# A change to a kernel

A Trainium2 kernel in Tile for eight cores. Each change is traced through the code before it is run; then its result is given, and at the end why.

## The inputs

From the reference program:

~~~python
D_MODEL = 1024
BATCH = 1
SEQ = 256
DEPTH = 2
N_MIXERS = 2
HEAD_DIM = 64
N_HEADS = D_MODEL // HEAD_DIM
ATTN_WIDTH = N_HEADS * HEAD_DIM
ROPE_THETA = 10000.0
NORM_EPS = 1e-6
NSA_KV_HEADS = 2
NSA_GROUP = N_HEADS // NSA_KV_HEADS
NSA_KV_WIDTH = NSA_KV_HEADS * HEAD_DIM
NSA_BRANCHES = 3
CMP_LEN = 32
CMP_STRIDE = 16
CMP_HIDDEN = 256
SLC_LEN = 64
SLC_TOP = 16
WIN_LEN = 512
NSA_IN = ATTN_WIDTH + 6 * NSA_KV_WIDTH + ATTN_WIDTH + NSA_BRANCHES * N_HEADS
SLC_Q_BLOCK = 32
WIN_Q_BLOCK = 128
DIL_PATTERNS = ((128, 1), (512, 4), (2048, 16))
DIL_GROUP_HEADS = (N_HEADS - 2 * (N_HEADS // 3), N_HEADS // 3, N_HEADS // 3)
DIL_IN = 4 * ATTN_WIDTH
DIL_Q_BLOCK = 32
kernel_name = "hybrid_nsa_dilated_adaln_trunk"
_drawn_inputs = setup_float32
def setup_float32(seed: int = 0) -> dict:
    key = jax.random.key(0)
    ks = jax.random.split(key, 16)
    n_a = len(range(0, DEPTH, N_MIXERS))
    n_b = len(range(1, DEPTH, N_MIXERS))
    D = D_MODEL
    def nrm(k, shape, s):
        return jax.random.normal(k, shape, jnp.float32) * s
    return {
        "x": nrm(ks[0], (BATCH, SEQ, D), 1.0),
        "c": nrm(ks[1], (BATCH, D), 1.0),
        "norm_g": 1.0 + nrm(ks[2], (DEPTH, D), 0.05),
        "ada_w": nrm(ks[3], (DEPTH, D, 3 * D), 0.5 * D ** -0.5),
        "ada_b": nrm(ks[4], (DEPTH, 3 * D), 0.02),
        "nsa_w_in": nrm(ks[5], (n_a, D, NSA_IN), D ** -0.5),
        "nsa_pe_k": nrm(ks[6], (n_a, CMP_LEN, HEAD_DIM), 0.1),
        "nsa_pe_v": nrm(ks[7], (n_a, CMP_LEN, HEAD_DIM), 0.1),
        "nsa_ck_w1": nrm(ks[8], (n_a, CMP_LEN * HEAD_DIM, CMP_HIDDEN), (CMP_LEN * HEAD_DIM) ** -0.5),
        "nsa_ck_w2": nrm(ks[9], (n_a, CMP_HIDDEN, HEAD_DIM), CMP_HIDDEN ** -0.5),
        "nsa_cv_w1": nrm(ks[10], (n_a, CMP_LEN * HEAD_DIM, CMP_HIDDEN), (CMP_LEN * HEAD_DIM) ** -0.5),
        "nsa_cv_w2": nrm(ks[11], (n_a, CMP_HIDDEN, HEAD_DIM), CMP_HIDDEN ** -0.5),
        "nsa_w_out": nrm(ks[12], (n_a, ATTN_WIDTH, D), ATTN_WIDTH ** -0.5),
        "dil_w_in": nrm(ks[13], (n_b, D, DIL_IN), D ** -0.5),
        "dil_w_out": nrm(ks[14], (n_b, ATTN_WIDTH, D), ATTN_WIDTH ** -0.5),
        "final_g": 1.0 + nrm(ks[15], (D,), 0.05),
    }
def setup_float32(seed=0):
    import zlib
    import numpy as np
    out = dict(_drawn_inputs(seed))
    spreads = {}
    factors = {'norm_g': 5.12,
     'ada_b': 4.402,
     'nsa_pe_k': 8.0,
     'nsa_pe_v': 8.0,
     'nsa_ck_w1': 4.085,
     'nsa_ck_w2': 4.026}
    for name, (base, spread) in spreads.items():
        noise = np.random.default_rng([zlib.crc32(name.encode()), seed]).standard_normal(out[name].shape)
        drawn = base * np.exp(spread * noise) if base else spread * noise
        out[name] = jnp.asarray(drawn.astype(out[name].dtype))
    for name, factor in factors.items():
        out[name] = (out[name] * factor).astype(out[name].dtype)
    return out
def setup_inputs():
    return {k: jnp.asarray(v).astype(jnp.bfloat16) for k, v in setup_float32(0).items()}
~~~

## The kernel

This version passes the check below. Parts that the changes do not touch are left out, as marked.

~~~python
import numpy as np
import ml_dtypes
import concourse.bass as bass
from concourse import mybir
BF = mybir.dt.bfloat16
FH = mybir.dt.float16
F32 = mybir.dt.float32
FR = mybir.dt.float32r
ACT = mybir.ActivationFunctionType
ALU = mybir.AluOpType
AX = mybir.AxisListType
GROUPS = [list(range(8))]
BIG = -1.0e30
ALL8 = ("core_a", "core_b", "hbm")
IN4 = ("core_b", "hbm")
def input_shard_spec():
    return {
        "ada_w": (None, None, ALL8),
        "ada_b": (None, ALL8),
        "nsa_ck_w1": (None, IN4, None),
        "nsa_cv_w1": (None, IN4, None),
        "nsa_pe_k": (None, IN4, None),
        "nsa_pe_v": (None, IN4, None),
    }
def _bf(a):
    return np.ascontiguousarray(np.asarray(a, np.float32).astype(ml_dtypes.bfloat16))
def _consts():
# ... lines 28 to 30 left out
    inv = 10000.0 ** (-np.arange(half, dtype=np.float64) / half)
    ang = np.arange(256)[None, :] * inv[:, None]
    bm = (p[:, None] % 32 == p[None, :] % 32).astype(np.float32) / 1024.0
    q = p[:, None]
    k = p[None, :]
    caus = np.where(k <= q, 0.0, BIG)
    causT = caus.T
    cmpm = np.zeros((128, 2, 2, 15), np.float32)
    for t in range(2):
        ok = (16 * np.arange(15) + 31)[None, :] <= (t * 128 + p)[:, None]
        cmpm[:, 0, t] = np.where(ok, 0.0, BIG)
        cmpm[:, 1, t] = ok[:, 0:1]
# ... lines 43 to 49 left out
    f32c = cmpm.reshape(128, 60).astype(np.float32)
    selb = np.zeros((8, 2, 128), np.float32)
    for b in range(2):
        for m in range(128):
            selb[2 * (m // 32) + b, b, m] = 1.0
    smalls = np.zeros((6, 1024), np.float32)
    for i in range(4):
# ... lines 57 to 68 left out
    for core in range(8):
        for h in range(2):
            win, dil = pat[grp[2 * core + h]]
            d = np.arange(256)[:, None] - np.arange(256)[None, :]
            m = np.where((d >= 0) & (d <= win) & (d % dil == 0), 0.0, BIG)
            masks[core, :, h] = np.concatenate([m[:128, :128], m[128:, :128], m[128:, 128:]], 1)
    return dict(
        f32c=f32c,
        csc=_bf(csc),
        bfc=_bf(np.concatenate([ident, caus, causT, bm], 1)),
        selb=selb.reshape(8, 256),
        smalls=_bf(smalls),
        repj=repj,
        corec=_bf(masks.reshape(8, 128, 768)),
    )
def kernel(tc, ins, outs):
    nc = tc.nc
    V, S, P, T, SP = nc.vector, nc.scalar, nc.gpsimd, nc.tensor, nc.sync
    dr = {k: nc.inline_tensor(v, name="c_" + k) for k, v in _consts().items()}
    with tc.sbuf_pool(name="sb", bufs=1) as sb, tc.psum_pool(name="ps", bufs=8) as ps, tc.manual_schedule():
        def tl(name, shape, dt=F32):
            return sb.tile(shape, dt, name=name)
        def bank(name, shape, dt=F32):
            return ps.tile(shape, dt, name=name, tag="bank")
        def hold(dst, src):
            V.tensor_copy(dst, src)
# ... lines 95 to 97 left out
        def open_hub(outs_):
            hub.outs = outs_
            hub.cm = tc.collective(replica_groups=GROUPS, shared_outs=outs_, sems=len(outs_))
            hub.cc = hub.cm.__enter__()
            hub.n = 0
        def send(dst, src, **kw):
            k = hub.n
            hub.n += 1
            inc = hub.cc.remote_dma_broadcast_einops(dst, src, remote_sem=hub.cc.sems[k], **kw)
            return k, inc, dst
        def recv(tok):
            k, inc, dst = tok
            hub.cc.wait_inc(hub.cc.sems[k], inc, acquire=[dst])
        AGP = dict(repeat="R p f -> S p R f")
        A2A = dict(rearrange="R p S f -> S p R f")
        def mm(out, lhsT, rhs, start, stop, **kw):
            T.matmul(out, lhsT, rhs, start=start, stop=stop, skip_group_check=True, **kw)
# ... lines 115 to 130 left out
        smalls = tl("smalls", [128, 1024], BF)
        selb = tl("selb", [8, 2, 128])
        rcn = tl("rcn", [32, 144])
        repj = tl("repj", [32, 128], FR)
        cn = rcn[:, 128:144]
        wo0 = tl("wo0", [128, 8, 128], BF)
# ... lines 137 to 142 left out
        S.dma_start(out=rowc[:], in_=ins["c"][0].rearrange("(c p) -> c p", p=128))
        S.dma_start(out=bfc[:, 0:128], in_=dr["bfc"][:, 0:128])
        def load_ada(l, h0, h1):
            for hh in range(h0, h1):
                SP.dma_start(out=ada[:, l, 2 * hh:2 * hh + 2, :],
                             in_=ins["ada_w"][l, 256 * hh:256 * hh + 256, :].rearrange("(c p) n -> p c n", p=128))
        def cols(off, n):
            return w_in[:, bass.ds(off, n)].rearrange("(c p) n -> p c n", p=128)
# ... lines 151 to 173 left out
        def loads_wz():
            SP.dma_start(out=f32c[:], in_=dr["f32c"][:, :])
            for i in range(2):
                SP.dma_start(out=wv[:, 4 * i:4 * i + 4, 134:262],
                             in_=cols(pid * 128 + 1792, 128)[:, 4 * i:4 * i + 4, :])
        wdl = ins["dil_w_in"][0].rearrange("(c p) (k n) -> p c k n", p=128, k=4)
        def load_wd(ids):
            for i in ids:
                for c in range(0, 8, 4):
                    SP.dma_start(out=wd[:, c:c + 4, i, :], in_=wdl[:, c:c + 4, i, bass.ds(pid * 128, 128)])
        wsrc = ins["nsa_w_out"][0].rearrange("(c p) n -> p c n", p=128)
        def load_wo0(i):
            SP.dma_start(out=wo0[:, 4 * i:4 * i + 4, :], in_=wsrc[:, 4 * i:4 * i + 4, bass.ds(pid * 128, 128)])
        def loads_w2():
            load_ada(1, 0, 4)
            load_wo0(0)
            load_wo0(1)
            SP.dma_start(out=smalls[0:6, :], in_=dr["smalls"][:, :])
            SP.dma_start(out=selb[:], in_=dr["selb"][:, :].rearrange("p (a b) -> p a b", a=2))
            load_wd((1,))
        def loads_w3():
            load_wd((2,))
            SP.dma_start(out=corec[:], in_=dr["corec"][bass.ds(pid, 1), :, :].rearrange("a p n -> (a p) n"))
            load_wd((3,))
            SP.dma_start(out=rcn[:], in_=dr["repj"][:, :])
            src = ins["dil_w_out"][0].rearrange("(c p) n -> p c n", p=128)
            for c in range(8):
                SP.dma_start(out=wo1[:, c, :], in_=src[:, c, :])
            for j in range(4):
                SP.dma_start(out=fgb[32 * j:32 * j + 32, :],
                             in_=ins["final_g"][256 * j:256 * j + 256].unsqueeze(0).to_broadcast([32, 256]))
# ... lines 205 to 218 left out
        xr = tl("xr", [128, 8, 32])
        ozr1 = tl("ozr1", [128, 8, 32], FH)
        ozs1 = tl("ozs1", [128, 8, 64], FH)
        evo = tl("evo", [128, 8, 256], BF)
        open_hub([modall[0][:], evp[:], modall[1][:], ozr[:, 0], ozr[:, 1], evh[:, 0], evh[:, 1], evs[:],
                  xr[:], ozs1[:], ozr1[:], evo[0:32], evo[32:64], evo[64:96], evo[96:128]])
        fz = tl("fz", [128, 512], BF)
        V.memset(fz[:], 0.0)
        nfill = [0]
        def fill(n, w=512):
            nfill[0] += 1
            f = bank("fill%d" % nfill[0], [128, 512])
            for _ in range(n):
                mm(f[:, 0:w], fz[:, 0:128], fz[:, 0:w], True, True)
# ... lines 233 to 249 left out
        V.memset(vaug[:, :, :, 64:65], 1.0)
        vaug1 = tl("vaug1", [128, 2, 2, 65], FH)
        V.memset(vaug1[:, :, :, 64:65], 1.0)
        onesh = tl("onesh", [128, 64], FH)
        V.memset(onesh[:], 1.0)
# ... lines 255 to 261 left out
        V.tensor_copy(e2h[:], e2b[:])
        oz5 = tl("oz5", [128, 2, 32], FH)
        V.memset(oz5[:], 0.0)
        nmT1 = tl("nmT1", [128, 256], BF)
        P.memset(smalls[:], 0.0)
        P.memset(nmT1[:], 0.0)
        idf = tl("idf", [128, 128])
        perm = tl("perm", [128, 128])
        pv4 = perm[:].rearrange("p (a b c) -> p a b c", a=2, b=2)
# ... lines 271 to 273 left out
        junk2 = tl("junk2", [128, 1024])
        fill(5)
        colps = bank("colps", [128, 32], BF)
        T.transpose(colps[:, 0:8], rowc[:, :], idb[0:8, 0:8])
# ... lines 278 to 286 left out
        V.tensor_copy(cols_sb[:, 0:8], colps[:, 0:8])
        S.activation(th[:], cT, ACT.Tanh, scale=0.5)
        for i in range(2):
            S.dma_start(out=wks[:, :, i, :], in_=cols((pidS // 4) * 64 + (1024 + 256 * (i + 1)), 64))
        V.scalar_tensor_tensor(junk2[:, 0:448], x_sb[:, 1, 576:1024], 1.0, x_sb[:, 1, 576:1024], ALU.mult, ALU.mult,
                               accum_out=ss[:, 2:3])
        V.scalar_tensor_tensor(sc32[:], th[:], 1.0, cT, ALU.add, ALU.mult)
        V.tensor_add(ss[:, 1:2], ss[:, 1:2], ss[:, 2:3])
        V.tensor_scalar(sc[:, :, 0], sc32[:], 0.5, None, ALU.mult)
        ms = tl("ms", [128, 2])
        V.tensor_scalar(ms[:], ss[:, 0:2], 1.0 / 1024.0, 1e-6, ALU.mult, ALU.add)
        V.scalar_tensor_tensor(sc[:, :, 1], sc32[:], 0.5, sc[:, :, 0], ALU.mult, ALU.subtract)
        rstd = tl("rstd", [128, 2])
        P.tensor_tensor(rstd[:], ms[:], nhalf[:], ALU.pow)
        P.tensor_copy(idf[:], idb)
        P.tensor_copy(wkc[0:1, 0, 0, 0:1], idf[0:1, 0:1])
        for b in range(2):
            P.tensor_copy(pv4[:, :, b, :], iv4[:, :, 1 - b, :])
        idfr = tl("idfr", [128, 128], FR)
        idh = tl("idh", [128, 128], FH)
        V.tensor_copy(idh[:], idb)
        A = [tl("A0", [128, 8]), tl("A1", [128, 8])]
        fl = [m[:].rearrange("p r j -> p (r j)") for m in modall]
        m3 = [tl("m30", [128, 3]), tl("m31", [128, 3])]
        def mod_mm(l, c0=0, c1=8, mp=None):
            if mp is None:
                mp = bank("mp%d" % l, [128, 3, 2])
                for j in range(3):
                    mm(mp[:, j, 0:1], rowb[:], idb[0:6, 3 * l + j:3 * l + j + 1], j == 0, False)
            for c in range(c0, c1):
                for j in range(3):
                    mm(mp[:, j, :], ada[:, l, c, 128 * j:128 * j + 128], sc[:, c, :], False, c == 7)
            return mp
        def mod_sum(l, mp):
            V.tensor_reduce(m3[l][:], mp[:], axis=AX.X, op=ALU.add)
        def mod_ag(l):
            recv(send(modall[l][:], m3[l][:], **AGP))
        def mod_a(l):
            V.scalar_tensor_tensor(A[l][:], fl[l][:, 8:16], 1.0, gT[:, l, :], ALU.add, ALU.mult)
        fill(2)
        xo = bank("xo", [128, 256])
        for t in range(2):
# ... lines 329 to 331 left out
        for t in range(2):
            V.tensor_scalar(dg[:, t, 0, :], idb, rstd[:, t:t + 1], None, ALU.mult)
        mp0 = mod_mm(0)
        V.scalar_tensor_tensor(dg[:, 0, 1, :], idb, rstd[:, 0:1], dg[:, 0, 0, :], ALU.mult, ALU.subtract)
# ... lines 336 to 341 left out
        hhi = tl("hhi", [128, 8, 256], FH)
        hf = tl("hf", [128, 8, 256], FR)
        wkcf = tl("wkcf", [128, 8, 128], FR)
        wksf = tl("wksf", [128, 8, 128], FR)
        wqf = tl("wqf", [128, 8, 128], FR)
        for i in range(4):
            P.tensor_copy(wksf[:, 2 * i:2 * i + 2], wks[:, 2 * i:2 * i + 2].rearrange("p c a b -> p c (a b)"))
# ... lines 349 to 361 left out
        for c in order:
            if (c // 2) % 2:
                V.tensor_scalar(hf[:, c, :], xhs[c], A[0][:, c:c + 1], fl[0][:, c:c + 1], ALU.mult, ALU.add)
            else:
                S.activation(hf[:, c, :], xhs[c], ACT.Identity, bias=fl[0][:, c:c + 1], scale=A[0][:, c:c + 1])
        S.activation(cs_sb[:], cs_ps[:], ACT.Copy)
        pkc = bank("pkc", [128, 256])
        pks = bank("pks", [128, 256])
        pq = bank("pq", [128, 256])
        def cseq(o):
            return (order[0], order[-1]) if o is pks else (0, 7)
        def proj(o, w, c):
            mm(o[:], w[:, c, :], hf[:, c, :], c == cseq(o)[0], c == cseq(o)[1])
# ... lines 375 to 378 left out
        x32 = tl("x32", [128, 2, 256])
        rr = tl("rr", [128, 2, 256], FR)
        ta = tl("ta", [128, 2, 256])
        tb = tl("tb", [128, 2, 256])
        kx = tl("kx", [128, 256], FR)
        sw = [bank("sw0", [128, 256]), bank("sw1", [128, 256])]
        for c in order:
            proj(pks, wksf, c)
        S.activation(x32[:, 0, :], pks[:], ACT.Copy)
        for i in range(2, 4):
            V.tensor_copy(wkcf[:, 2 * i:2 * i + 2], wkc[:, 2 * i:2 * i + 2].rearrange("p c a b -> p c (a b)"))
        for c in order[0:3]:
            V.tensor_copy(hhi[:, c, :], hf[:, c, :])
        S.activation(wqf[:, 4:6], wq[:, 4:6], ACT.Copy)
        V.tensor_copy(wqf[:, 6:8], wq[:, 6:8])
        for c in range(8):
            proj(pkc, wkcf, c)
        pet_ps = bank("pet_ps", [128, 8], BF)
        S.activation(kcs[:, 0, 0:232], pkc[:, bass.ds((pidS % 4) * 8, 232)], ACT.Copy)
        V.tensor_tensor(ta[:, 0, :], x32[:, 0, :], cosT, ALU.mult)
        V.tensor_tensor(kcs[:, 1, 0:232], pkc[:, bass.ds((pidV % 4) * 8, 232)], kcs[:, 0, 0:232], ALU.subtract)
        for c in order[3:6]:
            V.tensor_copy(hhi[:, c, :], hf[:, c, :])
        xres = tl("xres", [128, 256])
        S.activation(xres[:], xo[:], ACT.Copy)
        for c in range(8):
            proj(pq, wqf, c)
        mm(sw[0][:], perm[:], x32[:, 0, :], True, True)
        T.transpose(pet_ps[:], pe[:], idb[0:8, 0:8])
        S.activation(x32[:, 1, :], pq[:], ACT.Copy, scale=0.125)
        V.tensor_tensor(tb[:, 0, :], sw[0][:], sinT, ALU.mult)
        V.tensor_copy(kcs[:, 0, 240:248], pet_ps[:])
        P.tensor_tensor(rr[:, 0, :], ta[:, 0, :], tb[:, 0, :], ALU.add)
        q32 = x32[:, 1, :]
        qr = rr[:, 1, :]
# ... lines 414 to 416 left out
        def compress(kv, l0, l1):
            r0 = 64 * kv
            for l in range(l0, l1):
                for ch in range(2):
                    mm(pre_ps[kv][:, ch], w1[r0:r0 + 64, l, 128 * ch:128 * ch + 128], prev[r0:r0 + 64, :, 0:16, l],
                       l == 0 and ch == 0, l == 7)
        part = tl("part", [128, 2, 2, 15])
        peb = tl("peb", [128, 2, 2])
        def comp_red(kv):
            V.tensor_reduce(part[:, kv], pre_ps[kv][:, :, :, 0:15].rearrange("p c a n -> p c n a"),
                            axis=AX.X, op=ALU.add)
            V.tensor_copy(peb[:, kv, :], pre_ps[kv][:, :, 0, 15])
        def kk(h, b):
            return kr if h == b else kx[:]
# ... lines 431 to 433 left out
        PT = {(t, h): tl("PT%d%d" % (t, h), [128, 2, t + 1, 128], FH) for t in range(2) for h in range(2)}
        ptp = {}
        def s_max(t, h):
            nk = 128 * (t + 1)
            s = sps[t, h] = bank("s%d%d" % (t, h), [128, 2, 256])
            hs = slice(64 * h, 64 * h + 64)
            for b in (h, 1 - h):
                mm(s[:, b, 0:nk], qr[hs, 128 * t:128 * t + 128], kk(h, b)[hs, 0:nk], (b == h), False)
            for b in range(2):
                mm(s[:, b, 128 * t:128 * t + 128], idb, caus, False, True)
            V.tensor_reduce(negm[:, t, 2 * h:2 * h + 2], s[:, :, 0:nk], axis=AX.X, op=ALU.max, negate=True)
        def p_exp(t, h):
            for b in range(2):
                S.activation(Ps[t, h][:, b, :], sps[t, h][:, b, 0:128 * (t + 1)], ACT.Exp,
                             bias=negm[:, t, 2 * h + b:2 * h + b + 1])
        def p_T(t, h):
            ptp[t, h] = bank("pt%d%d" % (t, h), [128, 2, t + 1, 128], FH)
            for b in range(2):
                for kb in range(t + 1):
                    T.transpose(ptp[t, h][:, b, kb, :], Ps[t, h][:, b, 128 * kb:128 * kb + 128], idh[:])
        def p_cp(t, h, act):
            if act:
                S.activation(PT[t, h][:], ptp[t, h][:], ACT.Copy)
            else:
                V.tensor_copy(PT[t, h][:], ptp[t, h][:])
# ... lines 459 to 462 left out
        def v_mm(t):
            for c in range(8):
                mm(pv[:, t, :], hhi[:, c, 128 * t:128 * t + 128], wv[:, c, 0:134], c == 0, c == 7)
# ... lines 466 to 468 left out
        compress(1, 0, 8)
        S.activation(kx[0:64, :], rr[64:128, 0, :], ACT.Copy)
        S.activation(kx[64:128, :], rr[0:64, 0, :], ACT.Copy)
        fill(3)
        V.tensor_tensor(tb[:, 1, :], sw[1][:], sinT, ALU.mult)
        V.tensor_tensor(rr[:, 1, :], ta[:, 1, :], tb[:, 1, :], ALU.add)
        comp_red(0)
        comp_red(1)
        V.tensor_tensor(part[:], part[:], peb[:].unsqueeze(3).to_broadcast([128, 2, 2, 15]), ALU.add)
        tk_evp = send(evp[:], part[:].rearrange("p a b c -> p (a b c)"), **AGP)
        hold(f32c[0:1, 0:1], part[0:1, 0, 0, 0:1])
# ... lines 480 to 486 left out
        for t in range(2):
            P.tensor_scalar(dgr0[:, t, :], idf[:], rstd[:, t:t + 1], None, ALU.mult)
        inv0 = tl("inv0", [128, 2])
        V.scalar_tensor_tensor(inv0[:], ms[:], 32.0, rstd[:], ALU.mult, ALU.mult)
# ... lines 491 to 499 left out
        hidh = tl("hidh", [128, 2, 2, 2, 15], FH)
        V.tensor_reduce(pre[:], evp[:, bass.ds((pidV // 4) * 4, 4), :].rearrange("p r f -> p f r"), axis=AX.X, op=ALU.add)
        p_exp(1, 0)
        S.activation(pth[:], pre[:], ACT.Tanh, scale=0.5)
        s_max(1, 1)
        V.scalar_tensor_tensor(hid32[:], pth[:], 1.0, pre[:], ALU.add, ALU.mult)
        hv = hid32[:].rearrange("p (a b c) -> p a b c", a=2, b=2)
        V.scalar_tensor_tensor(hidh[:, 0].rearrange("p a b c -> p (a b c)"), pth[:], 1.0, pre[:], ALU.add, ALU.mult)
        P.tensor_tensor(hidh[:, 1], hv, hidh[:, 0], ALU.subtract)
        s_max(0, 1)
# ... lines 510 to 514 left out
        p_T(0, 0)
        p_cp(1, 0, False)
        kc_ps = bank("kc_ps", [128, 16])
        n = 0
# ... lines 519 to 527 left out
        for h in range(2):
            V.tensor_scalar(kbd[64 * h:64 * h + 64, h, :], kc_ps[64 * h:64 * h + 64, 0:15], 0.5, None, ALU.mult)
        P.tensor_copy(idfr[:], idf[:])
        cmb = tl("cmb", [128, 2, 2, 15], BF)
        P.tensor_copy(cmb[:], cmpm[:, 0].unsqueeze(2).to_broadcast([128, 2, 2, 15]))
        p_cp(0, 0, True)
        for h in range(2):
            V.tensor_scalar(vbd[32 * h:32 * h + 15, 64 * h:64 * h + 64], vc_ps[32 * h:32 * h + 15, :], 0.5, None,
                            ALU.mult)
        v_mm(1)
        sc_ps = bank("sc_ps", [128, 2, 2, 15])
        for t in range(2):
            mm(sc_ps[:, t].rearrange("p h n -> p (h n)"), q32[:, 128 * t:128 * t + 128],
               kbd[:].rearrange("p h n -> p (h n)"), t == 0, False)
        mm(sc_ps[:].rearrange("p t h n -> p (t h n)"), idb, cmb[:].rearrange("p t h n -> p (t h n)"), False, True)
        p_T(1, 1)
        p_T(0, 1)
        S.activation(gtt[:], pv[:, :, 128:134], ACT.Tanh, scale=0.5)
        S.activation(vaug[:, :, :, 0:64], pv[:, :, 0:128].rearrange("p t (b d) -> p t b d", b=2), ACT.Copy)
        scm = tl("scm", [128, 2, 2, 15])
        mxc = tl("mxc", [128, 2, 2])
        denc = tl("denc", [128, 2, 2])
        V.tensor_reduce(mxc[:], sc_ps[:], axis=AX.X, op=ALU.max)
        V.tensor_scalar(gt[:], gtt[:], 0.5, 0.5, ALU.mult, ALU.add)
        V.tensor_tensor(scm[:], sc_ps[:], mxc[:].unsqueeze(3).to_broadcast([128, 2, 2, 15]), ALU.subtract)
        gtv = gt[:].rearrange("p t (h b) -> p t h b", h=2)
# ... lines 554 to 556 left out
        S.activation(scm[:], scm[:], ACT.Exp)
        p_cp(1, 1, False)
        zt = tl("zt", [128, 256])
        z32 = tl("z32", [128, 256])
        sz = tl("sz", [128, 256])
        ob = [bank("o0", [128, 4, 65]), bank("o1", [128, 4, 65])]
        def o_mm(t):
            for b in range(2):
                for h in range(2):
                    for kb in range(t + 1):
                        mm(ob[t][:, 2 * b + h, :], PT[t, h][:, b, kb, :], vaug[:, kb, b, :],
                           b == 0 and h == 0 and kb == 0, kb == t)
        for c in range(4):
            mm(pz[:], wv[:, c, 134:262], hhi[:, c, :], c == 0, c == 7)
# ... lines 571 to 584 left out
        def cf_rec(t):
            V.reciprocal(cf[:, t], ob[t][:, :, 64].rearrange("p (b h) -> p b h", h=2))
        def cf_mul(t):
            V.tensor_tensor(cf[:, t], cf[:, t], gtv[:, t, :, 1:3].rearrange("p h b -> p b h"), ALU.mult)
        def om_mul(t):
            V.tensor_tensor(om[:, t], ob[t][:, :, 0:64],
                            cf[:, t].rearrange("p b h -> p (b h)").unsqueeze(2).to_broadcast([128, 4, 64]), ALU.mult)
        cfc = tl("cfc", [128, 2, 2])
        cf_rec(0)
        V.tensor_reduce(denc[:], scm[:], axis=AX.X, op=ALU.add)
        cf_mul(0)
        V.reciprocal(cfc[:], denc[:])
# ... lines 597 to 600 left out
        om_mul(0)
        om_mul(1)
        S.activation(zt[:], pz[:], ACT.Tanh, scale=0.5)
        S.activation(z32[:], pz[:], ACT.Copy, scale=0.5)
        V.scalar_tensor_tensor(sz[:], zt[:], 1.0, z32[:], ALU.add, ALU.mult)
        fill(1)
        et_ps = bank("et_ps", [64, 2, 128], FH)
        for t in range(2):
            T.transpose(et_ps[:, t, :], ec[:, t].rearrange("p h n -> p (h n)"), idh[:])
        ecT = tl("ecT", [64, 256], FH)
        S.activation(ecT[:], et_ps[:].rearrange("p t q -> p (t q)"), ACT.Copy)
        ozps = [bank("ozp%d" % t, [128, 128]) for t in range(2)]
        for t in range(2):
            for b in range(2):
                mm(ozps[t][:], om[:, t, 2 * b:2 * b + 2, :].rearrange("p h d -> p (h d)"), idh[:], b == 0, False)
        for t in range(2):
            mm(ozps[t][:], vbd[:], ecT[:, 128 * t:128 * t + 128], False, True)
            V.tensor_tensor(ozT[:, t, :], ozps[t][:], sz[:, 128 * t:128 * t + 128], ALU.mult)
            toks.append(send(ozr[:, t], ozT[:, t, :], **AGP))
        mp1 = mod_mm(1)
        mod_sum(1, mp1)
        tk_m1 = send(modall[1][:], m3[1][:], **AGP)
        hold(wd[0:1, 0, 0, 0:1], ozT[0:1, 1, 0:1])
        load_wd((0,))
        rb0_ps = bank("rb0_ps", [128, 256])
        mm(rb0_ps[:], ones1[:], dgr0[:].rearrange("p t q -> p (t q)"), True, True)
        S.activation(rbc0[:], rb0_ps[:], ACT.Copy)
        recv(toks[0])
        recv(toks[1])
        recv(tk_m1)
        fill(1)
        yT = bank("yT", [128, 256])
        a1own = tl("a1own", [128, 1])
        bw_ps = bank("bw_ps", [128, 4, 2])
        bw = tl("bw", [128, 4])
        def bias_mm(ids, first):
            for i in ids:
                for c in range(8):
                    mm(bw_ps[:, i, :], wd[:, c, i, :], bhl[:, c, :], first and i == ids[0] and c == 0, c == 7)
        stp = bank("stp", [128, 2])
        toks = []
        bp_ps = bank("bp_ps", [128, 2])
        bp = tl("bp", [128, 2])
        gp = bank("gp", [8, 128])
        gb = bank("gb", [128, 2, 128])
        gs = tl("gs", [8, 128])
        gateb = tl("gateb", [128, 256])
        for t in range(2):
            ts = slice(128 * t, 128 * t + 128)
            for r in range(8):
                mm(yT[:, ts], wo0[:, r, :], ozr[:, t, r, :], r == 0, r == 7)
            V.scalar_tensor_tensor(xn[:, ts], yT[:, ts], gcol[:, 0:1], xres[:, ts], ALU.mult, ALU.add)
            if t == 0:
                V.scalar_tensor_tensor(a1own[:], fl[1][:, bass.ds(pidV + 8, 1)], 1.0, g1own[:], ALU.add, ALU.mult)
            V.scalar_tensor_tensor(hs2[:, ts], xn[:, ts], a1own[:, 0:1], rbc0[:, ts], ALU.mult, ALU.mult)
            S.activation(sq[:, ts], xn[:, ts], ACT.Square)
            if t == 0:
                T.transpose(gp[:], fl[1][:, 16:24], idf[:])
                S.activation(gs[:], gp[:], ACT.Copy)
                toks.append(send(evh[:, 0], hs2[:, ts], **AGP))
                bhl = tl("bhl", [128, 8, 2], BF)
                V.tensor_copy(bhl[:, :, 0], fl[1][:, 0:8])
                V.tensor_tensor(bhl[:, :, 1], fl[1][:, 0:8], bhl[:, :, 0], ALU.subtract)
        fill(2)
        for t in range(2):
            mm(stp[:, t:t + 1], sq[:, 128 * t:128 * t + 128], onec[:], True, True)
        V.tensor_scalar(st[:], stp[:], 128e-6, None, ALU.add)
        toks.append(send(evs[:], st[:], **AGP))
        toks.append(send(evh[:, 1], hs2[:, 128:256], **AGP))
        hold(wd[0:1, 0, 2, 0:1], st[0:1, 0:1])
        loads_w3()
        toks.append(send(xr[:], xn[:].rearrange("p (s f) -> p s f", s=8), **A2A))
        p1 = [bank("pq1", [128, 256]), bank("pk1", [128, 256])]
        bias_mm((0, 1), True)
        V.tensor_reduce(bw[:, 0:2], bw_ps[:, 0:2, :], axis=AX.X, op=ALU.add)
        V.tensor_scalar(bw[:, 0:1], bw[:, 0:1], 0.125, None, ALU.mult)
        recv(toks[0])
        recv(toks[1])
        def proj1(t, i):
            for c in range(8):
                mm(p1[i][:, 128 * t:128 * t + 128], wd[:, c, i, :], evh[:, t, c, :], c == 0, c == 7)
        proj1(0, 1)
        mm(bp_ps[:], perm[:], bw[:, 0:2], True, True)
        proj1(0, 0)
        ms1 = tl("ms1", [128, 2])
        V.tensor_reduce(ms1[:], evs[:].rearrange("p r t -> p t r"), axis=AX.X, op=ALU.add)
        V.tensor_copy(bp[:], bp_ps[:])
        rb1 = tl("rb1", [128, 2, 256], FR)
        rbt = tl("rbt", [128, 2, 256])
        V.tensor_scalar(rb1[:, 1, :], cosT, bw[:, 1:2], None, ALU.mult)
        rs1 = tl("rs1", [128, 2])
        P.tensor_tensor(rs1[:], ms1[:], nhalf[:], ALU.pow)
        dgr = tl("dgr", [128, 2, 128])
        for t in range(2):
            V.tensor_scalar(dgr[:, t, :], idf[:], rs1[:, t:t + 1], inv0[:, t:t + 1], ALU.mult, ALU.mult)
        V.scalar_tensor_tensor(rb1[:, 1, :], sinT, bp[:, 1:2], rb1[:, 1, :], ALU.mult, ALU.add)
        P.tensor_scalar(rbt[:, 0, :], cosT, bw[:, 0:1], None, ALU.mult)
        P.tensor_scalar(rbt[:, 1, :], sinT, bp[:, 0:1], None, ALU.mult)
        P.tensor_tensor(rb1[:, 0, :], rbt[:, 0, :], rbt[:, 1, :], ALU.add)
        rs1v = tl("rs1v", [128, 2])
        V.tensor_tensor(rs1v[:], rs1[:], inv0[:], ALU.mult)
        rb_ps = bank("rb_ps", [128, 256])
        pv1 = bank("pv1", [128, 2, 128])
        pz1 = bank("pz1", [128, 256])
        sw1 = [bank("sw10", [128, 256]), bank("sw11", [128, 256])]
        y32 = tl("y32", [128, 2, 256])
        ta1 = tl("ta1", [128, 2, 256], FR)
        tb1 = tl("tb1", [128, 2, 256], FR)
        recv(toks[2])
        recv(toks[3])
        proj1(1, 1)
        proj1(1, 0)
        qr1 = tl("qr1", [128, 256], FR)
        kr1 = tl("kr1", [128, 256], FR)
        rbc = tl("rbc", [128, 256])
        S.activation(y32[:, 1, :], p1[1][:], ACT.Copy)
        S.activation(y32[:, 0, :], p1[0][:], ACT.Copy, scale=0.125)
        mm(rb_ps[:], ones1[:], dgr[:].rearrange("p t q -> p (t q)"), True, True)
        mm(sw1[1][:], perm[:], y32[:, 1, :], True, True)
        mm(sw1[0][:], perm[:], y32[:, 0, :], True, True)
        for b in range(2):
            mm(gb[:, b, :], selb[:, b, :], gs[:], True, True)
        S.activation(gateb[:], gb[:].rearrange("p b n -> p (b n)"), ACT.Copy, scale=3.0)
        cosr = tl("cosr", [128, 256])
        sinr = tl("sinr", [128, 256])
        rrp = bank("rrp", [128, 2, 256])
        V.tensor_tensor(sinr[:], rb_ps[:], sinT, ALU.mult)
        V.tensor_tensor(cosr[:], rb_ps[:], cosT, ALU.mult)
        for i in (1, 0):
            V.tensor_tensor(tb1[:, i, :], sw1[i][:], sinr[:], ALU.mult)
            V.tensor_tensor(ta1[:, i, :], y32[:, i, :], cosr[:], ALU.mult)
        for k, x in enumerate((rb1, tb1, ta1)):
            mm(rrp[:, 1, :], idfr[:], x[:, 1, :], k == 0, k == 2)
        for k, x in enumerate((rb1, tb1)):
            mm(rrp[:, 0, :], idfr[:], x[:, 0, :], False, k == 1)
        S.activation(kr1[:], rrp[:, 1, :], ACT.Copy)
        S.activation(rbc[:], rb_ps[:], ACT.Copy)
        V.tensor_tensor(qr1[:], ta1[:, 0, :], rrp[:, 0, :], ALU.add)
        for c in range(8):
            mm(pv1[:, 0, :], evh[:, 0, c, :], wd[:, c, 2, :], c == 0, c == 7)
        for c in range(8):
            mm(pv1[:, 1, :], evh[:, 1, c, :], wd[:, c, 2, :], c == 0, c == 7)
        x1n = tl("x1n", [128, 256], FR)
        mk = corec[:].rearrange("p (h n) -> p h n", h=2)
        negm1 = tl("negm1", [128, 2, 2], BF)
        negf1 = tl("negf1", [128, 2, 2])
        Ps1 = tl("Ps1", [128, 2, 384], FH)
        Pd = tl("Pd", [128, 2, 384], FH)
        for h in range(2):
            hs = slice(64 * h, 64 * h + 64)
            s = bank("s1_%d" % h, [128, 384])
            mm(s[:, 0:128], qr1[hs, 0:128], kr1[hs, 0:128], True, False)
            mm(s[:, 128:384], qr1[hs, 128:256], kr1[hs, :], False, False)
            mm(s[:], idb, mk[:, h, :], False, True)
            V.tensor_reduce(negm1[:, 0, h:h + 1], s[:, 0:128], axis=AX.X, op=ALU.max, negate=True)
            V.tensor_reduce(negm1[:, 1, h:h + 1], s[:, 128:384], axis=AX.X, op=ALU.max, negate=True)
            V.tensor_copy(negf1[:, :, h:h + 1], negm1[:, :, h:h + 1])
            for t in range(2):
                cs1 = slice(0, 128) if t == 0 else slice(128, 384)
                S.activation(Ps1[:, h, cs1], s[:, cs1], ACT.Exp, bias=negf1[:, t, h:h + 1])
        for c in range(8):
            mm(pz1[:], wd[:, c, 3, :], evh[:, :, c, :], c == 0, c == 7)
        nm1_ps = bank("nm1_ps", [2, 2, 128], BF)
        for h in range(2):
            pt = bank("pt1_%d" % h, [128, 384], FH)
            for kb in range(3):
                T.transpose(pt[:, 128 * kb:128 * kb + 128], Ps1[:, h, 128 * kb:128 * kb + 128], idh[:])
            V.tensor_copy(Pd[:, h, :], pt[:])
            if h == 0:
                bias_mm((2, 3), False)
                for t in range(2):
                    T.transpose(nm1_ps[:, t, :], negm1[:, t, :], idb)
                S.activation(nmT1[0:2, :], nm1_ps[:].rearrange("p t q -> p (t q)"), ACT.Copy)
        for t in range(2):
            S.activation(vaug1[:, t, :, 0:64], pv1[:, t, :].rearrange("p (h d) -> p h d", h=2), ACT.Copy,
                         scale=rs1v[:, t:t + 1])
        V.tensor_reduce(bw[:, 2:4], bw_ps[:, 2:4, :], axis=AX.X, op=ALU.add)
        bzh = tl("bzh", [128, 1])
        V.tensor_scalar(bzh[:], bw[:, 3:4], 0.5, None, ALU.mult)
        zu = tl("zu", [128, 256])
        V.tensor_tensor(zu[:], pz1[:], rbc[:], ALU.mult)
        zt1 = tl("zt1", [128, 256])
        z321 = tl("z321", [128, 256])
        S.activation(zt1[:], zu[:], ACT.Tanh, scale=0.5, bias=bzh[:, 0:1])
        S.activation(z321[:], zu[:], ACT.Identity, scale=0.5, bias=bzh[:, 0:1])
        pay = tl("pay", [128, 8, 32], FH)
        pst = tl("pst", [128, 8, 64], FH)
        mr_ps = bank("mr_ps", [128, 256])
        mm(mr_ps[:], selm, nmT1[:], True, True)
        sz1 = tl("sz1", [128, 256])
        V.scalar_tensor_tensor(sz1[:], zt1[:], 1.0, z321[:], ALU.add, ALU.mult)
        S.activation(pst[:, :, 32:64].bitcast(BF), mr_ps[:].rearrange("p (s f) -> p s f", s=8), ACT.Copy)
        o1 = [bank("oA", [128, 2, 65]), bank("oB", [128, 2, 65])]
        dT = bank("dT", [128, 256])
        for t in range(2):
            for h in range(2):
                mm(o1[t][:, h, :], Pd[:, h, 128 * t:128 * t + 128], vaug1[:, 0, h, :], h == 0, t == 0)
                if t == 1:
                    mm(o1[t][:, h, :], Pd[:, h, 256:384], vaug1[:, 1, h, :], False, True)
        for h in range(2):
            hs = slice(64 * h, 64 * h + 64)
            mm(dT[hs, :], onesh[:], Pd[:, h, 0:256], True, False, tile_position=(0, 64 * h))
            mm(dT[hs, 128:256], onesh[:], Pd[:, h, 256:384], False, True, tile_position=(0, 64 * h))
        S.activation(pst[:, :, 0:32], dT[:].rearrange("p (s f) -> p s f", s=8), ACT.Copy)
        rd = tl("rd", [128, 2, 2])
        om1 = tl("om1", [128, 2, 2, 64], FH)
        for t in range(2):
            V.reciprocal(rd[:, t], o1[t][:, :, 64])
        for t in range(2):
            V.tensor_tensor(om1[:, t], o1[t][:, :, 0:64], rd[:, t].unsqueeze(2).to_broadcast([128, 2, 64]), ALU.mult)
        ozp1 = bank("ozq", [128, 256], FH)
        for t in range(2):
            T.transpose(ozp1[:, 128 * t:128 * t + 128], om1[:, t].rearrange("p h d -> p (h d)"), idh[:])
        xnat = bank("xnat", [128, 256])
        for r in range(8):
            j = r // 2
            mm(xnat[32 * j:32 * j + 32, 128 * (r % 2):128 * (r % 2) + 128], xr[:, r, :], idf[:], True, True,
               tile_position=(0, 32 * j))
        tk_st = send(ozs1[:], pst[:], **A2A)
        V.scalar_tensor_tensor(pay[:], ozp1[:].rearrange("p (s f) -> p s f", s=8), bw[:, 2:3],
                               sz1[:].rearrange("p (s f) -> p s f", s=8), ALU.add, ALU.mult)
        S.activation(x1n[:], xnat[:], ACT.Copy)
        bm = tl("bm", [128, 128], FR)
        P.tensor_copy(repj[:], rcn[:, 0:128])
        P.tensor_copy(bm[:], bfc[:, 384:512])
        fill(2)
        tk_oz = send(ozr1[:], pay[:], **A2A)
        recv(tk_st)
        recv(tk_oz)
        mn = bank("mn", [32, 2, 16])
        for r in range(8):
            mm(mn[:, 0, 2 * r:2 * r + 2], ozs1[:, r, 32:64].bitcast(BF), e2b[:], r == 0, True)
        for r in range(8):
            mm(mn[:, 1, 2 * r:2 * r + 2], ozs1[:, r, 0:32], e2h[:], False, True)
        mnb = tl("mnb", [32, 1])
        V.tensor_reduce(mnb[:], mn[:, 0, :], axis=AX.X, op=ALU.min)
        dcn = tl("dcn", [32, 16])
        V.tensor_tensor(dcn[:], mn[:, 1, :], cn, ALU.mult)
        ew = tl("ew", [32, 16])
        S.activation(ew[:], mn[:, 0, :], ACT.Exp, scale=-1.0, bias=mnb[:, 0:1])
        S.activation(warm[:, 1:2], ones1[:, 0:1], ACT.Sqrt)
        for i in range(2):
            V.tensor_copy(oz5[64 * i:64 * i + 64, i, :], ozr1[64 * i:64 * i + 64, 5, 0:32])
        y = [bank("y%d" % i, [128, 256]) for i in range(3)]
        lists = [[ozr1[:, r, 0:32] for r in range(3)], [ozr1[:, 3, 0:32], ozr1[:, 4, 0:32], oz5[:, 0, :]],
                 [oz5[:, 1, :], ozr1[:, 6, 0:32], ozr1[:, 7, 0:32]]]
        wr = [[0, 1, 2], [3, 4, 5], [5, 6, 7]]
        for g in range(3):
            for i in range(3 if g < 2 else 2):
                for j in range(4):
                    mm(y[g][32 * j:32 * j + 32, :], lists[g][i], wo1[:, wr[g][i], 256 * j:256 * j + 256],
                       i == 0, i == 2, tile_position=(0, 32 * j))
        for j in range(4):
            mm(y[2][32 * j:32 * j + 32, :], lists[2][2], wo1[:, 7, 256 * j:256 * j + 256], False, True,
               tile_position=(0, 32 * j))
        G = tl("G", [128, 3, 256], FR)
        V.tensor_tensor(G[:, 0, :], y[0][:], gateb[:], ALU.mult)
        wg = tl("wg", [32, 4], FR)
        ej = tl("ej", [32, 2, 16])
        for g, (a0, a1) in enumerate(((0, 6), (6, 11), (11, 16), (0, 16))):
            V.scalar_tensor_tensor(ej[:, g // 3, a0:a1], ew[:, a0:a1], 1.0, dcn[:, a0:a1], ALU.mult, ALU.mult,
                                   accum_out=wg[:, g:g + 1])
        alp = bank("alp", [128, 4])
        mm(alp[:], repj[:], wg[:], True, True)
        V.tensor_tensor(G[:, 1, :], y[1][:], gateb[:], ALU.mult)
        V.tensor_tensor(G[:, 2, :], y[2][:], gateb[:], ALU.mult)
        alb = tl("alb", [128, 4])
        V.tensor_copy(alb[:], alp[:])
        dga = tl("dga", [128, 4, 128], FR)
        for g in (0, 2):
            S.activation(dga[:, g, :], idf[:], ACT.Copy, scale=alb[:, g:g + 1])
        for g in (3, 1):
            V.tensor_scalar(dga[:, g, :], idf[:], alb[:, g:g + 1], None, ALU.mult)
        epw = tl("epw", [128, 1])
        V.scalar_tensor_tensor(epw[:], alb[:, 3:4], 1e-6, alb[:, 3:4], ALU.mult, ALU.mult)
        x2 = bank("x2", [128, 256])
        mm(x2[:], dga[:, 3, :], x1n[:], True, False)
        for g in range(3):
            mm(x2[:], dga[:, g, :], G[:, g, :], False, g == 2)
        s1 = tl("s1", [128, 1], FR)
        with nc.allow_low_precision(reason="row sums feed one fp32r matmul"):
            S.activation(junk[:, 0:256], x2[:], ACT.Square, accum_out=s1[:, 0:1])
        mps = bank("mps", [128, 1])
        mm(mps[:], bm[:], s1[:], True, True)
        rs2 = tl("rs2", [128, 1])
        S.activation(rs2[:], mps[:, 0:1], ACT.Sqrt, bias=epw[:, 0:1])
        V.reciprocal(rs2[:], rs2[:])
        fin = tl("fin", [128, 256], BF)
        V.scalar_tensor_tensor(fin[:], x2[:], rs2[:, 0:1], fgb[:], ALU.mult, ALU.mult)
        ov = outs[0][0].rearrange("(r t) (j n) -> j t r n", t=32, n=256)
        toks = [send(evo[32 * j:32 * j + 32], fin[32 * j:32 * j + 32], **AGP) for j in range(4)]
        for j in range(4):
            recv(toks[j])
            (SP, S)[j % 2].dma_start(out=ov[j], in_=evo[32 * j:32 * j + 32])
        hub.cm.__exit__(None, None, None)
~~~

## The check

Each version is built for the chip and then run in the instruction-level simulator with its race detector on. The run must end, and the outputs must be finite and agree with the reference within bounds. A version can fail by a data race, a semaphore race, a deadlock, NaN or inf, wrong values, a read of memory that it has not written, or a refusal by the build. The simulator fills memory that was never written with NaN and refuses most reads of bytes that still belong to an earlier tile. Tile gives a tile its slot at its first write; tiles of one tag take their slots in the order in which the code first writes them, while other ready work may be reordered; a deadlock over slots is found when the kernel is built. The race detector takes semaphore waits and drains, with what follows from them, as order. Queue order serves between TensorE's matmuls and transposes, except in the row-tile case below; on another engine it does not order a compute instruction's write after an earlier compute instruction's read, whatever the distance. It also counts as data races, when nothing orders them, two engines on one PSUM bank and 32-partition quadrant, reads included; two matmuls from different row tiles of one tiling mode into one bank and quadrant; and two Pool instructions in which different Q7 cores both read or both write the same 16 partitions, the cores being counted from each operand's start partition. A wait on an engine's compute instruction covers its earlier compute instructions. Most reads of SBUF or PSUM bytes last written under another tensor's name are refused, padding included.

## Change 1, to the kernel above

~~~diff
--- before.py
+++ after.py
@@ -718,26 +718,26 @@
         mm(rb_ps[:], ones1[:], dgr[:].rearrange("p t q -> p (t q)"), True, True)
         mm(sw1[1][:], perm[:], y32[:, 1, :], True, True)
         mm(sw1[0][:], perm[:], y32[:, 0, :], True, True)
-        for b in range(2):
-            mm(gb[:, b, :], selb[:, b, :], gs[:], True, True)
-        S.activation(gateb[:], gb[:].rearrange("p b n -> p (b n)"), ACT.Copy, scale=3.0)
         cosr = tl("cosr", [128, 256])
         sinr = tl("sinr", [128, 256])
-        rrp = bank("rrp", [128, 2, 256])
+        rrp = [bank("rrp%d" % i, [128, 256]) for i in range(2)]
         V.tensor_tensor(sinr[:], rb_ps[:], sinT, ALU.mult)
         V.tensor_tensor(cosr[:], rb_ps[:], cosT, ALU.mult)
         for i in (1, 0):
             V.tensor_tensor(tb1[:, i, :], sw1[i][:], sinr[:], ALU.mult)
             V.tensor_tensor(ta1[:, i, :], y32[:, i, :], cosr[:], ALU.mult)
-        for k, x in enumerate((rb1, tb1, ta1)):
-            mm(rrp[:, 1, :], idfr[:], x[:, 1, :], k == 0, k == 2)
-        for k, x in enumerate((rb1, tb1)):
-            mm(rrp[:, 0, :], idfr[:], x[:, 0, :], False, k == 1)
-        S.activation(kr1[:], rrp[:, 1, :], ACT.Copy)
-        S.activation(rbc[:], rb_ps[:], ACT.Copy)
-        V.tensor_tensor(qr1[:], ta1[:, 0, :], rrp[:, 0, :], ALU.add)
         for c in range(8):
             mm(pv1[:, 0, :], evh[:, 0, c, :], wd[:, c, 2, :], c == 0, c == 7)
+        for k, x in enumerate((rb1, tb1, ta1)):
+            mm(rrp[1][:], idfr[:], x[:, 1, :], k == 0, k == 2)
+        for k, x in enumerate((rb1, tb1)):
+            mm(rrp[0][:], idfr[:], x[:, 0, :], k == 0, k == 1)
+        S.activation(kr1[:], rrp[1][:], ACT.Copy)
+        S.activation(rbc[:], rb_ps[:], ACT.Copy)
+        for t in range(2):
+            S.activation(vaug1[:, t, :, 0:64], pv1[:, t, :].rearrange("p (h d) -> p h d", h=2), ACT.Copy,
+                         scale=rs1v[:, t:t + 1])
+        V.tensor_tensor(qr1[:], ta1[:, 0, :], rrp[0][:], ALU.add)
         for c in range(8):
             mm(pv1[:, 1, :], evh[:, 1, c, :], wd[:, c, 2, :], c == 0, c == 7)
         x1n = tl("x1n", [128, 256], FR)
@@ -760,35 +760,33 @@
                 S.activation(Ps1[:, h, cs1], s[:, cs1], ACT.Exp, bias=negf1[:, t, h:h + 1])
         for c in range(8):
             mm(pz1[:], wd[:, c, 3, :], evh[:, :, c, :], c == 0, c == 7)
+        for b in range(2):
+            mm(gb[:, b, :], selb[:, b, :], gs[:], True, True)
+        S.activation(gateb[:], gb[:].rearrange("p b n -> p (b n)"), ACT.Copy, scale=3.0)
+        zu = tl("zu", [128, 256])
+        V.tensor_tensor(zu[:], pz1[:], rbc[:], ALU.mult)
         nm1_ps = bank("nm1_ps", [2, 2, 128], BF)
+        pt1 = [bank("pt1_%d" % h, [128, 384], FH) for h in range(2)]
         for h in range(2):
-            pt = bank("pt1_%d" % h, [128, 384], FH)
             for kb in range(3):
-                T.transpose(pt[:, 128 * kb:128 * kb + 128], Ps1[:, h, 128 * kb:128 * kb + 128], idh[:])
-            V.tensor_copy(Pd[:, h, :], pt[:])
+                T.transpose(pt1[h][:, 128 * kb:128 * kb + 128], Ps1[:, h, 128 * kb:128 * kb + 128], idh[:])
+            V.tensor_copy(Pd[:, h, :], pt1[h][:])
             if h == 0:
                 bias_mm((2, 3), False)
                 for t in range(2):
                     T.transpose(nm1_ps[:, t, :], negm1[:, t, :], idb)
                 S.activation(nmT1[0:2, :], nm1_ps[:].rearrange("p t q -> p (t q)"), ACT.Copy)
-        for t in range(2):
-            S.activation(vaug1[:, t, :, 0:64], pv1[:, t, :].rearrange("p (h d) -> p h d", h=2), ACT.Copy,
-                         scale=rs1v[:, t:t + 1])
-        V.tensor_reduce(bw[:, 2:4], bw_ps[:, 2:4, :], axis=AX.X, op=ALU.add)
-        bzh = tl("bzh", [128, 1])
-        V.tensor_scalar(bzh[:], bw[:, 3:4], 0.5, None, ALU.mult)
-        zu = tl("zu", [128, 256])
-        V.tensor_tensor(zu[:], pz1[:], rbc[:], ALU.mult)
+                V.tensor_reduce(bw[:, 2:4], bw_ps[:, 2:4, :], axis=AX.X, op=ALU.add)
+                bzh = tl("bzh", [128, 1])
+                V.tensor_scalar(bzh[:], bw[:, 3:4], 0.5, None, ALU.mult)
         zt1 = tl("zt1", [128, 256])
         z321 = tl("z321", [128, 256])
         S.activation(zt1[:], zu[:], ACT.Tanh, scale=0.5, bias=bzh[:, 0:1])
-        S.activation(z321[:], zu[:], ACT.Identity, scale=0.5, bias=bzh[:, 0:1])
         pay = tl("pay", [128, 8, 32], FH)
         pst = tl("pst", [128, 8, 64], FH)
         mr_ps = bank("mr_ps", [128, 256])
         mm(mr_ps[:], selm, nmT1[:], True, True)
-        sz1 = tl("sz1", [128, 256])
-        V.scalar_tensor_tensor(sz1[:], zt1[:], 1.0, z321[:], ALU.add, ALU.mult)
+        S.activation(z321[:], zu[:], ACT.Identity, scale=0.5, bias=bzh[:, 0:1])
         S.activation(pst[:, :, 32:64].bitcast(BF), mr_ps[:].rearrange("p (s f) -> p s f", s=8), ACT.Copy)
         o1 = [bank("oA", [128, 2, 65]), bank("oB", [128, 2, 65])]
         dT = bank("dT", [128, 256])
@@ -808,14 +806,17 @@
             V.reciprocal(rd[:, t], o1[t][:, :, 64])
         for t in range(2):
             V.tensor_tensor(om1[:, t], o1[t][:, :, 0:64], rd[:, t].unsqueeze(2).to_broadcast([128, 2, 64]), ALU.mult)
-        ozp1 = bank("ozq", [128, 256], FH)
-        for t in range(2):
-            T.transpose(ozp1[:, 128 * t:128 * t + 128], om1[:, t].rearrange("p h d -> p (h d)"), idh[:])
         xnat = bank("xnat", [128, 256])
         for r in range(8):
             j = r // 2
             mm(xnat[32 * j:32 * j + 32, 128 * (r % 2):128 * (r % 2) + 128], xr[:, r, :], idf[:], True, True,
                tile_position=(0, 32 * j))
+        fill(1)
+        sz1 = tl("sz1", [128, 256])
+        V.scalar_tensor_tensor(sz1[:], zt1[:], 1.0, z321[:], ALU.add, ALU.mult)
+        ozp1 = bank("ozq", [128, 256], FH)
+        for t in range(2):
+            T.transpose(ozp1[:, 128 * t:128 * t + 128], om1[:, t].rearrange("p h d -> p (h d)"), idh[:])
         tk_st = send(ozs1[:], pst[:], **A2A)
         V.scalar_tensor_tensor(pay[:], ozp1[:].rearrange("p (s f) -> p s f", s=8), bw[:, 2:3],
                                sz1[:].rearrange("p (s f) -> p s f", s=8), ALU.add, ALU.mult)
@@ -823,7 +824,7 @@
         bm = tl("bm", [128, 128], FR)
         P.tensor_copy(repj[:], rcn[:, 0:128])
         P.tensor_copy(bm[:], bfc[:, 384:512])
-        fill(2)
+        fill(4)
         tk_oz = send(ozr1[:], pay[:], **A2A)
         recv(tk_st)
         recv(tk_oz)
~~~

### Trace

**Step 1. The diff, hunk by hunk.**
- Hunk 1a: the `gb` matmuls and the `gateb` copy leave their place before `cosr`.
- Hunk 1b: the one bank `rrp` `[128, 2, 256]` becomes two banks, `rrp0` and `rrp1`, `[128, 256]` F32 each, tag `bank`. The start flag of the second group becomes `k == 0`.
- Hunk 1c: the `pv1[:, 0, :]` matmuls move in front of the `rrp` groups. The two `vaug1` activations, which read `pv1` and `rs1v`, move up between `rbc` and `qr1`. The `pv1[:, 1, :]` matmuls keep their place after `qr1`.
- Hunk 2a: the `gb` matmuls and `gateb` land after the `pz1` matmuls, and `zu` moves up behind them.
- Hunk 2b: `pt` becomes the list `pt1`. The `bw[:, 2:4]` reduce and `bzh` move into the `h == 0` arm. `z321` moves behind the `mr_ps` matmul.
- Hunk 3: `sz1` and the `ozq` transposes move after `xnat`, with a new `fill(1)` between.
- Hunk 4: `fill(2)` becomes `fill(4)`.

**Step 2. Moving `gb`.** Does a reader of `gateb` now come too early? The first reader is `V.tensor_tensor(G[:, 0, :], y[0][:], gateb[:], ALU.mult)`, far below the new place. `gs` is written by `S.activation(gs[:], gp[:], ACT.Copy)` in the `t == 0` arm of the `yT` loop, and `selb` is loaded by `loads_w2`. Both are still above. `gb` is `[128, 2, 128]` F32, 1024 bytes, one bank. Its two matmuls each carry `start=True`. The second clears the written-bits of the first group, but that group is already complete and nothing adds to it. This closes.

**Step 3. Splitting `rrp`.** In the old code one bank held both groups, so the second used `False` as its start flag. With two banks, does the second group still start cleanly? For `rrp[0]` the loop gives k = 0 with start True, stop False (`rb1`), then k = 1 with start False, stop True (`tb1`). For `rrp[1]` it gives True at k = 0 (`rb1`), neither flag at k = 1 (`tb1`), stop at k = 2 (`ta1`). The Trainium skill, on its PSUM page, states that the first matmul of a group clears the bits over its own 2 KiB bank on the quadrants it writes, so neither group touches the other's bits. `kr1` reads `rrp[1][:]` and `qr1` adds `rrp[0][:]` to `ta1[:, 0, :]`, the same sums as before. This closes.

**Step 4. The moved `pv1` and `vaug1` lines.** The new text, in order:
- `mm(pv1[:, 0, :], evh[:, 0, c, :], wd[:, c, 2, :], c == 0, c == 7)` for c = 0 to 7;
- the `rrp` groups, `kr1`, `rbc`;
- `for t in range(2): S.activation(vaug1[:, t, :, 0:64], pv1[:, t, :]..., scale=rs1v[:, t:t + 1])`;
- `qr1`;
- `mm(pv1[:, 1, :], evh[:, 1, c, :], wd[:, c, 2, :], c == 0, c == 7)` for c = 0 to 7.

Is every byte of `pv1` written before it is read? `pv1` is `[128, 2, 128]` F32. Half 0 is bytes 0 to 511 of the bank and half 1 is bytes 512 to 1023.

Trip t = 0 reads `pv1[:, 0, :]`. The eight matmuls above it at c = 0, 4 (middle) and 7 (last) write exactly those bytes. `rs1v` was written by `V.tensor_tensor(rs1v[:], rs1[:], inv0[:], ALU.mult)` well above. This trip is sound.

Trip t = 1 reads `pv1[:, 1, :]`, bytes 512 to 1023. The only writers of that half are the matmuls after `qr1`, and they follow in the code. Could some other line fill it earlier? `pv1 = bank("pv1", [128, 2, 128])` only names the tile. No memset touches it, and the half-0 matmuls address only columns 0 to 127. A matmul with the start flag clears bits and not data outside its output, by the same PSUM page, so it does not write half 1 either.

Could the scheduler put the matmuls first? The dependencies come from the order of the code: the later matmul is a write after an earlier read of `pv1[:, 1, :]`, so it is made to wait for the activation. That fixes the bad order.

What lies in those bytes? `pv1` takes its slot at its first write, the matmul c = 0 of half 0. By then all eight slots of tag `bank` have served many tiles, for example `fill` tiles of 512 F32 that cover a whole bank. Half 1 therefore holds bytes last written under another tile's name, or bytes never written. Either way the read is of the refused kind.

**Step 5. After the read.** If the read were let through, `vaug1[:, 1, :, 0:64]` would keep stale values. `mm(o1[t][:, h, :], Pd[:, h, 256:384], vaug1[:, 1, h, :], False, True)` would carry them into the output, since no later line rewrites `vaug1`. Wrong values would be the second consequence, met later.

**Step 6. Slots, for a deadlock that the build would meet first.** New order of first writes: `bw_ps`, `pk1`, `bp_ps`, `pq1`, `rb_ps`, `sw11`, `sw10`, `pv1`, `rrp1`, `rrp0`, `s1_0`, `s1_1`, `pz1`, `gb`, `pt1_0`, `nm1_ps`, `pt1_1`, `mr_ps`, `oA`, `oB`, `dT`, `xnat`, a fill, `ozq`, a fill.

At `rrp0`, tiles with accesses still to come are `bw_ps` (until the `bw[:, 2:4]` reduce), `rb_ps` (until `rbc`), `pv1`, `rrp1` and itself: five. `sw10` and `sw11` had their last reads in the `tb1` loop. At `gb`, the live ones are `bw_ps`, `pz1` and `gb`. `gb` is read by `gateb` before `pt1_0` is written. At `nm1_ps`, `bw_ps`, itself and perhaps `pt1_0` remain. At the second new fill, `xnat` (until `x1n`), `ozq` and the fill remain. The count stays below eight throughout, so no cycle over slots arises.

**Step 7. `zu`, `bzh`, `z321`, `sz1`.** `zu` reads `pz1` after its eight matmuls and `rbc` after its copy. The `bw[:, 2:4]` reduce follows `bias_mm((2, 3), False)`, whose operands are unchanged, and `bzh` follows it ahead of both of its readers. `z321` precedes `sz1`, which precedes `pay`, and `pay` also reads `bw[:, 2:3]`, written earlier. These close.

**Step 8. `xnat`, `ozq` and the fills.** `xr` was received by `recv(toks[3])` before `proj1(1, 1)`, so the `xnat` matmuls read landed data. Their outputs use one row tile with four column tiles on separate quadrants, as their `tile_position=(0, 32 * j)` shows. The `ozq` transposes still follow `om1`. The extra fills write fresh banks from `fz`, set by `V.memset(fz[:], 0.0)`. These close.

**Step 9. Forecast.** One fault is certain on every schedule: at t = 1 the `vaug1` activation reads `pv1[:, 1, :]` before any matmul has written that half. The build finds no slot cycle and no illegal operand in the printed lines. The simulator should therefore stop at this read, before any value reaches the output. A refusal by the builder of an early read is a faint alternative, and wrong values would follow only if the read were allowed.

Verdict before the run: it reads memory that it has not written, or goes out of bounds (chance of passing: 2 in 100).

### Result

The version read memory that it had not written, or went out of bounds.

~~~text
concourse.bass_interp.WorkerFailure: Worker process crashed during simulation: 1 (exit code 1), 2 (exit code 1), 4 (exit code 1), 5 (exit code 1), 6 (exit code 1), 7 (exit code 1), 8 (exit code 1)
Worker 1 raised RuntimeError: Attempt to read data for psum tensor pv1_848 (id: 52) accessed memory that's potentially conflicting with
- pq_355 (line 92, id: 13)
(The other workers' errors are in this exception's `raised`, and on stderr.)
~~~

## Trying a fix

Step 4 found this fault. Worker 1's message names `pv1_848`, id 52: trip `t = 1` meets bytes of `pq_355`, id 13, allocated at line 92. A repair must write half 1 first; moving the whole `vaug1` loop behind those matmuls is smallest.

~~~diff
--- before.py
+++ after.py
@@ -735,10 +735,10 @@
         S.activation(kr1[:], rrp[1][:], ACT.Copy)
         S.activation(rbc[:], rb_ps[:], ACT.Copy)
-        for t in range(2):
-            S.activation(vaug1[:, t, :, 0:64], pv1[:, t, :].rearrange("p (h d) -> p h d", h=2), ACT.Copy,
-                         scale=rs1v[:, t:t + 1])
         V.tensor_tensor(qr1[:], ta1[:, 0, :], rrp[0][:], ALU.add)
         for c in range(8):
             mm(pv1[:, 1, :], evh[:, 1, c, :], wd[:, c, 2, :], c == 0, c == 7)
+        for t in range(2):
+            S.activation(vaug1[:, t, :, 0:64], pv1[:, t, :].rearrange("p (h d) -> p h d", h=2), ACT.Copy,
+                         scale=rs1v[:, t:t + 1])
         x1n = tl("x1n", [128, 256], FR)
         mk = corec[:].rearrange("p (h n) -> p h n", h=2)
~~~

Both halves of `pv1` now have their eight matmuls before either `vaug1` activation, and the loop still precedes `s1_0` and the `o1` matmuls. `pv1` ends before `s1_0` is written, so the peak near `rrp0` stays at five banks of eight. The remaining risk is a fault in the later moves of `gb`, `ozq` or the fills that the early stop hid; their operands are written in order, so it seems small. Chance of passing: 93 in 100.

The patched version was refused by the build.

~~~text
(Matmult: I-1139)Source Kernel "test_kernel:timed_kernel"File "kernel.py",line 114 [INTERNAL_ERROR] [NCC_IXCG864] ISA check failed - Please open a support ticket at https:/issues/new. You may also be able to obtain more information using the 'XLA_IR_DEBUG' and 'XLA_HLO_DEBUG' environment variables.
~~~

### A second try, on top of the first

The run shows no read of unwritten `pv1`; a build refusal now shows. It names a `Matmult`, `I-1139`, at line 114, where `mm` calls `T.matmul`. If instructions and tiles share one counter, as the suffix of `pv1_848` suggests, counting the printed statements from there lands near the end, likely on `mm(mps[:], bm[:], s1[:], True, True)`: 1135, or 1139 with one number per `recv`. It is the only printed float32r matmul with one moving column. The kernel before the change and change 1, which was built, hold the same line, so what the first patch altered for it, likely a placement, cannot be read from the text. A repair can remove the float32r encoding there. Declaring `bm` and `s1` as F32 does so and keeps every moved line, whereas padding `s1` would need another written column.

~~~diff
--- before.py
+++ after.py
@@ -822,5 +822,5 @@
                                sz1[:].rearrange("p (s f) -> p s f", s=8), ALU.add, ALU.mult)
         S.activation(x1n[:], xnat[:], ACT.Copy)
-        bm = tl("bm", [128, 128], FR)
+        bm = tl("bm", [128, 128])
         P.tensor_copy(repj[:], rcn[:, 0:128])
         P.tensor_copy(bm[:], bfc[:, 384:512])
@@ -879,5 +879,5 @@
         for g in range(3):
             mm(x2[:], dga[:, g, :], G[:, g, :], False, g == 2)
-        s1 = tl("s1", [128, 1], FR)
+        s1 = tl("s1", [128, 1])
         with nc.allow_low_precision(reason="row sums feed one fp32r matmul"):
             S.activation(junk[:, 0:256], x2[:], ACT.Square, accum_out=s1[:, 0:1])
~~~

The `mps` matmul becomes a plain F32 one, a form that `xnat` already uses with `idf`, and its sums lose no precision. Sizes, slots and order stay as they are, so no race or space total changes. The weak point is the identification: the number was matched by counting, and the unchanged line was legal before. If another matmul is meant, the same refusal returns. Chance of passing: 38 in 100.

The patched version passed the check.

The patched version passed, so the order of `pv1` and the F32 form of `mps` hold together; it was not run on a chip. The patch cures both and gives up the float32r `mps` matmul and the early `vaug1` trip `t = 0`. "the only printed float32r matmul with one moving column" is unproven: `stp` also has one, and the dtypes of `sq` and `onec` are left out. The shared counter remains an inference.

## Why change 1 failed

The deciding rule, that most reads of bytes last written under another tensor's name are refused, comes from the check and the message. Before the change, the `vaug1` loop stood after the matmuls of both halves, further down.

The second fault is a refusal by the build. Every instruction must pass its ISA check, and the message names a `Matmult`. The two runs differ only in the dtypes of `bm` and `s1`, and the printed matmul that reads them is `mm(mps[:], bm[:], s1[:], True, True)`, so its float32r form bears the refusal. Why the same line was accepted before change 1, and in change 1 itself, which was built before its run stopped at the `pv1` read, is not shown. The second patch removes the refused form without showing what made it illegal.

A chip would be harmed by the first fault (not run): the order in the code makes the half-1 matmuls wait for the read. The Trainium skill's PSUM page says that nothing resets the data, so stale `pq` values would enter `vaug1[:, 1]`, which the `o1[1]` matmul uses.

The trace in hindsight. The forecast was right, and by the real cause. Step 4 decided it. Step 6 is false in "At the second new fill, `xnat` (until `x1n`), `ozq` and the fill remain": `pay` and `x1n` stand before `fill(4)`, so `ozq` and `xnat` have had their last reads and only the fill remains, one tile. The conclusion that no slot cycle arises stands, since the patched version was built and ran.

Step 9's "no illegal operand in the printed lines" did not hold for the build after the first try, which refused a matmul; the trace did not look for that. Step 4's old owner was left open, with a fill as its example; the message settles it as `pq`. Step 5's wrong values remain not run. Step 2 rests on a call of `loads_w2` that is left out.

To carry over. When a change hoists a loop that reads a PSUM tile in parts, check for each trip that the matmuls writing that very part stand above it. The tile's other half may still belong to an earlier tile in the slot.
